# A change to a kernel

A Trainium2 kernel in Tile. Each change is traced through the code before it is run; then its result is given, and at the end why.

## The inputs

From the reference program:

~~~python
D_MODEL = 1024
BATCH = 1
SEQ = 512
DEPTH = 2
CHUNK = 64
N_MIXERS = 2
N_CONV_LAYERS = (DEPTH + 1) // 2
N_SSD_LAYERS = DEPTH // 2
N_MOD = 6
EPS = 1e-6
SC_WIDTH = 3
M_EXPAND = 2
M_D_INNER = M_EXPAND * D_MODEL
M_HEAD_DIM = 64
M_N_HEADS = M_D_INNER // M_HEAD_DIM
M_N_GROUPS = 8
M_HEADS_PER_GROUP = M_N_HEADS // M_N_GROUPS
M_D_STATE = 128
M_CONV_WIDTH = 4
M_CONV_DIM = M_D_INNER + 2 * M_N_GROUPS * M_D_STATE
M_IN_DIM = M_D_INNER + M_CONV_DIM + M_N_HEADS
SSD_CHUNK = CHUNK
D_FF = -(-8 * D_MODEL // (3 * 256)) * 256
DEPTH_2 = 1
PLE_DIM = 256
GM_WIDTH = 512
GM_GROUPS = 8
GM_CHUNK = 128
HG_HEADS = 4
HG_KEY = 128
HG_VAL = 128
HG_CHUNK = 64
HG_KW = HG_HEADS * HG_KEY
HG_VW = HG_HEADS * HG_VAL
IN_SPLITS = [GM_WIDTH, GM_WIDTH, HG_KW, HG_KW, HG_VW, HG_VW, D_MODEL, D_MODEL]
IN_COLS = sum(IN_SPLITS)
N_GROUPS = 4
EXP_PER_GROUP = 8
N_EXPERTS = N_GROUPS * EXP_PER_GROUP
TOP_K = 2
D_EXPERT = 512
MOE_BLOCK = 128
_drawn_inputs = setup_inputs
def setup_inputs(seed=0):
    out = dict(first_inputs(seed))
    for name, value in second_inputs(seed + 1).items():
        if name != "x":
            out[name + "_2"] = value
    return out
def setup_inputs(seed=0):
    import zlib
    import numpy as np
    out = dict(_drawn_inputs(seed))
    spreads = {}
    factors = {'m_conv_b': 3.434,
     'm_norm_g': 93.281,
     'gm_ln_g_2': 37.984,
     'gm_ln_b_2': 63.894,
     'hg_lb_param_2': 8.0,
     'hg_norm_g_2': 3.04,
     'g_ple_2': 20.112,
     'gm_b_sp_2': 3.502}
    for name, (base, spread) in spreads.items():
        noise = np.random.default_rng([zlib.crc32(name.encode()), seed]).standard_normal(out[name].shape)
        drawn = base * np.exp(spread * noise) if base else spread * noise
        out[name] = __import__('jax').numpy.asarray(drawn.astype(out[name].dtype))
    for name, factor in factors.items():
        out[name] = (out[name] * factor).astype(out[name].dtype)
    return out
~~~

## The kernel

This version passes the check below. Parts that the changes do not touch are left out, as marked.

~~~python
from contextlib import ExitStack, contextmanager
import numpy as np
import concourse.bass as bass
import concourse.tile as tile
from concourse import mybir
from concourse.bass import ds
FT = mybir.dt.float32
FR = mybir.dt.float32r
I32 = mybir.dt.int32
AF = mybir.ActivationFunctionType
OP = mybir.AluOpType
PSUM = bass.MemoryType.PSUM
S = 512
D = 1024
KT = 8
FFT = 22
EPS = 1e-6
HALF = (slice(0, 256), slice(256, 512))
FULL = (slice(0, 512),)
# ... lines 20 to 45 left out
    r["f_in"] = np.stack([tiled(w) for w in i["f_w_in"]])
    r["f_out"] = np.stack([tiled(w) for w in i["f_w_out"]])
# ... lines 48 to 70 left out
class Block:
    def __init__(self, k, pp, pos, held):
        self.k, self.pp = k, pp
        nc = k.nc
        oh = k.temp("ooh", 256).rearrange("p (c s) -> p c s", c=4)
        nc.vector.tensor_tensor(oh, k.iota64[:, None, :].to_broadcast([128, 4, 64]),
                                pos[:, 0, :, None].to_broadcast([128, 4, 64]), op=OP.is_equal)
        ohr = k.temp("oohr", 256).bitcast(FR).rearrange("p (c s) -> p c s", c=4)
        nc.vector.tensor_copy(ohr, oh)
        xt, self.yh, self.yl = [t[:64] for t in held]
        po = k.psa("poo")
        for c in range(4):
            nc.tensor.transpose(po[:64, c * 128:(c + 1) * 128], oh[:, c], k.ident)
        self.OT = pp.tile([128, S], FR, name="OT", tag="OT", bufs=2)[:64]
        nc.vector.tensor_copy(self.OT, po[:64])
        pgc = k.psa("pogc")
# ... lines 87 to 92 left out
        for dh in range(2):
            ps = k.pp.tile([128, S], FT, name="mm", tag="mm", bufs=MMB)
            for c in range(4):
                for n, ht in enumerate((k.hth, k.htl)):
                    nc.tensor.matmul(ps[:64], ohr[:, c], ht[c][dh], start=c == 0 and n == 0, stop=c == 3 and n == 1)
            nc.scalar.activation(xt[:, dh * 512:(dh + 1) * 512], ps[:64], AF.Copy, scale=self.gc[:, 1:2])
        self.xg = k.temp("oxg").rearrange("p (k s) -> p k s", k=8)
        px = k.psa("pox")
# ... lines 101 to 103 left out
    def first(self, w1, w3):
        self.at = self.k.expert_in(self.pp, w1, w3, lambda kt: self.xg[:, kt])
    def second(self, dh, w2):
        nc, gc = self.k.nc, self.gc[:, 0:1]
        ps = self.k.pp.tile([128, S], FT, name="mm", tag="mm", bufs=MMB)[:64]
        for f in range(4):
            nc.tensor.matmul(ps, self.at[:, f], w2(f), start=f == 0, stop=f == 3)
        o = slice(dh * 512, (dh + 1) * 512)
        nc.scalar.activation(self.yh[:, o], ps, AF.Copy, scale=gc)
        nc.vector.scalar_tensor_tensor(self.yl[:, o], ps, gc, self.yh[:, o].bitcast(FT), op0=OP.mult, op1=OP.subtract)
    def third(self):
        self.k.combine([(self.yh, self.yl, self.OT)], FULL[0])
class Kernel:
    def __init__(self, tc, a, dbg=None):
        self.tc, self.nc, self.a, self.dbg = tc, tc.nc, a, dbg or {}
        self.ctx = ExitStack()
        self.sq_ring = None
    def pool(self, name, **kw):
        return self.ctx.enter_context(self.tc.tile_pool(name=name, bufs=1, **kw))
    def setup(self):
        nc, tc = self.nc, self.tc
        self.cp = self.pool("consts")
        self.wp = self.pool("weights")
        self.ap = self.pool("acts")
        self.dp = self.pool("scratch", space=bass.MemoryType.DRAM)
        self.tctx = ExitStack()
        self.tp = self.tctx.enter_context(tc.tile_pool(name="tmp", bufs=1, reuse_waits="tile"))
        self.pp = self.pool("psum", space=PSUM)
# ... lines 132 to 134 left out
        jp = self.tp.tile([128, 256], FT, name="jp", tag="th", bufs=TH)[:, :128].bitcast(I32)
# ... lines 136 to 151 left out
    def v(self, name, j=None, n=1):
        lo, hi = _V[name]
        if j is None:
# ... lines 155 to 160 left out
    def dump(self, name, aps):
        if name in self.dbg:
            for j, t in enumerate(aps):
                self.nc.sync.dma_start(self.dbg[name][j], t if t.dtype == FT else t.bitcast(FT))
    def ada_start(self, pp):
        nc = self.nc
        cb = pp.tile([128, D], FT, name="cb")
        c = self.a["c"]
        nc.sync.dma_start(cb, bass.AP(tensor=c.tensor, offset=c.offset, ap=[[0, 128], [1, D]]))
        nc.scalar.activation(cb, cb, AF.Silu)
        self.cb = cb
    def ada_col(self, j):
        nc = self.nc
        w = self.wp.tile([128, 1024], FT, name="w32", tag="w32", bufs=W32)
# ... lines 175 to 198 left out
    def rsqrt_dve(self, v):
# ... lines 200 to 204 left out
        for _ in range(NI):
# ... lines 206 to 211 left out
    def sq_add(self, acc, src, first, eng=0):
        nc = self.nc
        n = src.shape[-1]
        if first:
            nc.scalar.activation(acc, src, AF.Square)
            return
        sq = self.half("sq")[:, :n] if n <= 256 else self.temp("sq", n)
        nc.scalar.activation(sq, src, AF.Square)
        (nc.gpsimd if eng else nc.vector).tensor_tensor(acc, acc, sq, op=OP.add)
    def rstd(self, accs, scale=1.0, bcast=True, dve=False):
        nc = self.nc
        accs = accs if type(accs) is list else [accs]
        q = accs[0].shape[-1] // 128
        ps = self.psa("nps")
        for j in range(q):
            for i, acc in enumerate(accs):
# ... lines 228 to 230 left out
        r = self.rsqrt_dve(v) if dve else self.rsqrt(v)
        return self.to_all(r) if bcast else r
    def square_sums(self, n, plan):
        accs, out = {}, []
        def add(k, src):
            e = plan[k]
            if e == "m" or e not in accs:
                acc = self.half("sq")[:, :n] if e == "m" else self.tp.tile([128, 256], FT, name="acch", tag="acch", bufs=NA)[:, :n]
                self.nc.scalar.activation(acc, src, AF.Square)
                accs[e] = acc
                out.append(acc)
            else:
                sq = self.half("sq")[:, :n]
                self.nc.scalar.activation(sq, src, AF.Square)
                {"d": self.nc.vector, "p": self.nc.gpsimd}[e].tensor_tensor(accs[e], accs[e], sq, op=OP.add)
            return out
        return add
    def to_all(self, r):
        q = r.shape[-1]
        pb = self.psa("npb")[:, :q * 128]
        for j in range(q):
            self.nc.tensor.transpose(pb[:, j * 128:(j + 1) * 128], r[:, j:j + 1].to_broadcast([128, 128]), self.ident)
        return pb
    def weight(self, src, k, whole=False, dst=None, eng=None):
        nc = self.nc
        w = self.wp.tile([128, 8, 128], FT, name="w32", tag="w32", bufs=W32)
        nc.sync.dma_start(w[:, :k], src)
        pool, bufs, x = self.wp, WHL, ""
        if self.extra:
            self.nw += 1
            if self.nw % (WHL + EX) >= WHL:
                pool, bufs, x = self.extra, EX, "x"
        wh, wl = dst or [pool.tile([128, 8, 128], FR, name=n, tag=n, bufs=bufs) for n in ("wh" + x, "wl" + x)]
        nc.scalar.activation(wh[:, :k], w[:, :k], AF.Copy)
        (eng or nc.vector).tensor_tensor(wl[:, :k], w[:, :k], wh[:, :k].bitcast(FT), op=OP.subtract)
        if whole:
            return wh, wl
        return [(wh[:, j], wl[:, j]) for j in range(k)]
    def mm(self, out, w, x, sl, ks=None):
        nc, n = self.nc, len(w)
        for k in range(n) if ks is None else ks:
            (wh, wl), (xh, xl) = w[k], x[k]
            nc.tensor.matmul(out, wh, xh[:, sl], start=k == 0, stop=False)
            nc.tensor.matmul(out, wh, xl[:, sl], start=False, stop=False)
            nc.tensor.matmul(out, wl, xh[:, sl], start=False, stop=k == n - 1)
    def mtile(self, w, x, sl):
        n = sl.stop - sl.start
        ps = self.pp.tile([128, S], FT, name="mm", tag="mm", bufs=MMB)[:, :n]
        self.mm(ps, w, x, sl)
        return ps
    def split(self, dst, src, eng=None):
        h, l = dst
        self.nc.scalar.activation(h, src, AF.Copy)
        (eng or self.nc.vector).tensor_tensor(l, src, h.bitcast(FT), op=OP.subtract)
    def pair(self, tag, bufs, pool=None):
        pool = pool or self.ap
        return (pool.tile([128, S], FR, name=tag + "h", tag=tag + "h", bufs=bufs),
                pool.tile([128, S], FR, name=tag + "l", tag=tag + "l", bufs=bufs))
    def temp(self, name, n=S):
        return self.tpool.tile([128, S], FT, name=name, tag="tmp", bufs=self.tbufs)[:, :n]
    def half(self, name):
        if self.sq_ring and name == "sq":
            return self.sq_ring()
        return self.tp.tile([128, 256], FT, name=name, tag=name, bufs=TH if name == "th" else SQ)
    @contextmanager
    def phase(self, name, tmp=0):
        with self.tc.tile_pool(name=name, bufs=1, reuse_waits="tile") as pp:
            if tmp:
                self.tpool, self.tbufs = pp, tmp
            yield pp
    def q8(self, name, dt=FT):
        return self.qp.tile([128, 4, S], dt, name=name, tag="q8", bufs=Q8)
    def later(self, n):
        for _ in range(n):
            if self.todo:
                self.todo.pop(0)()
    def psa(self, name):
        return self.pp.tile([128, S], FT, name=name, tag="aux", bufs=8 - MMB)
    def first_norm(self, h, A, Sh):
        for sl in HALF:
# ... lines 311 to 314 left out
    def modulate(self, r, sl, h, A, Sh, each=None):
        nc = self.nc
        n = sl.stop - sl.start
        for kt in range(KT):
            t = self.half("th")[:, :n]
            nc.vector.scalar_tensor_tensor(t, self.x[kt][:, sl], A[:, kt:kt + 1], r, op0=OP.mult, op1=OP.mult)
            hh, hl = h[kt]
            if Sh is None:
                nc.scalar.activation(hh[:, sl], t, AF.Copy)
                nc.vector.tensor_tensor(hl[:, sl], t, hh[:, sl].bitcast(FT), op=OP.subtract)
                if each:
                    each(kt, t)
            else:
                nc.scalar.activation(hh[:, sl], t, AF.Identity, bias=Sh[:, kt:kt + 1])
                nc.vector.scalar_tensor_tensor(hl[:, sl], t, Sh[:, kt:kt + 1], hh[:, sl].bitcast(FT),
                                               op0=OP.add, op1=OP.subtract)
    def residual(self, r, sl, s, y):
        nc = self.nc
        n = sl.stop - sl.start
        B, add = self.modB[:, s], self.square_sums(n, SP[s])
        for kt in range(KT):
            t = self.half("th")[:, :n]
# ... lines 337 to 340 left out
    def new_h(self):
        return [self.pair("h", 8) for _ in range(KT)]
    def out_and_norm(self, pp, weights, x, s, prev, skew, nxt):
        nc = self.nc
        y = prev or [pp.tile([128, S], FT, name="y", tag="y", bufs=8) for _ in range(KT)]
        acc = self.tp.tile([128, S], FT, name="accy", tag="accy", bufs=1)
        accs = [acc[:, HALF[0]], acc[:, HALF[1]]]
        def done(m, ps, sl):
            if prev:
                nc.vector.tensor_tensor(y[m][:, sl], ps, y[m][:, sl], op=OP.add)
                src = y[m][:, sl]
            else:
                nc.scalar.activation(y[m][:, sl], ps, AF.Copy)
                src = y[m][:, sl]
            self.sq_add(acc[:, sl], src, m == 0, m in YP[s])
        ws = {}
# ... lines 357 to 360 left out
        for m in range(n_full, KT):
            ws[m] = weights[m]()
            done(m, self.mtile(ws[m], x, HALF[0]), HALF[0])
        h = self.new_h()
        for half in (0, 1):
            sl = HALF[half]
            if half:
                for m in range(n_full, KT):
                    done(m, self.mtile(ws[m], x, sl), sl)
            with self.tc.high_priority():
                r = self.rstd(accs[half])
# ... lines 372 to 375 left out
    def first_steps(self, pp, ms):
        nc, a = self.nc, self.a
        acc = self.tp.tile([128, S], FT, name="accy", tag="accy", bufs=1)
        for kt in range(KT):
            for i, sl in enumerate(HALF):
# ... lines 381 to 384 left out
        h, ws, ps = self.new_h(), [], []
        for kt in range(KT):
# ... lines 387 to 392 left out
            t = self.temp("t")
            nc.vector.scalar_tensor_tensor(t, self.x[kt], A, r, op0=OP.mult, op1=OP.mult)
            nc.scalar.activation(h[kt][0], t, AF.Identity, bias=Sh)
            nc.vector.scalar_tensor_tensor(h[kt][1], t, Sh, h[kt][0].bitcast(FT), op0=OP.add, op1=OP.subtract)
            for i in range(len(ws)):
                self.mm(ps[i], ws[i], h, FULL[0], (kt,))
            if kt < len(ms):
                ws.append(self.weight(a["a_in"][ms[kt]], 8, eng=nc.gpsimd))
                ps.append(self.pp.tile([128, S], FT, name="mm", tag="mm", bufs=MMB) if kt < 4 else self.psa("mma"))
                self.mm(ps[kt], ws[kt], h, FULL[0], range(kt + 1))
        return h, ps
    def conv_mixer(self, pp, skew, nxt):
        nc, a = self.nc, self.a
        u = []
        tiles = [m for j in range(KT) for m in (8 + j, 16 + j, j)]
        h, ahead = self.first_steps(pp, tiles[:6])
        for j in range(KT):
            cv = pp.tile([128, S + 2], FT, name="cv", tag="cv", bufs=2)
            nc.gpsimd.memset(cv[:, 0:2], 0.0)
            u.append(self.pair("hid", KT, pp))
            if j >= 2:
                ws = [self.weight(a["a_in"][m], 8) for m in tiles[3 * j:3 * j + 3]]
            self.later((0, 0, 2, 5, 5, 5, 5, 4)[j])
            product = lambda i: ahead[3 * j + i] if j < 2 else self.mtile(ws[i], h, FULL[0])
            pc = product(0)
            c = self.temp("cc")
            nc.scalar.activation(c, pc, AF.Copy)
            pv = product(1)
            nc.vector.tensor_tensor(cv[:, 2:], c, pv, op=OP.mult)
            t = self.temp("cu")
            k = lambda w: self.v("a_conv", 8 * w + j)
            nc.vector.tensor_scalar(t, cv[:, :S], k(0), None, op0=OP.mult)
            nc.vector.scalar_tensor_tensor(t, cv[:, 1:1 + S], k(1), t, op0=OP.mult, op1=OP.add)
            nc.vector.scalar_tensor_tensor(t, cv[:, 2:], k(2), t, op0=OP.mult, op1=OP.add)
            pb = product(2)
            nc.vector.tensor_tensor(t, t, pb, op=OP.mult)
            self.split(u[j], t)
# ... lines 430 to 437 stand in the diff
            hid = []
            pend = []
            def gu(j, ws, o, sl):
                n = sl.stop - sl.start
                pg = self.mtile(ws[0], h, sl)
                g = self.temp("g", n)
                nc.scalar.activation(g, pg, AF.Silu)
                pu = self.mtile(ws[1], h, sl)
                t = self.temp("gu", n)
                nc.vector.tensor_tensor(t, g, pu, op=OP.mult)
                self.split((o[0][:, sl], o[1][:, sl]), t)
# ... lines 449 to 454 stand in the diff
                    pend.append((j, ws, o))
                    gu(j, ws, o, HALF[0])
                    if j == lead - 1:
                        for q in pend:
# ... lines 459 to 464 stand in the diff
            first = y is None
            if first:
                y = [pp.tile([128, S], FT, name="y", tag="y", bufs=8) for _ in range(KT)]
            for m in range(KT):
                ps = self.mtile(wt(m), hid, FULL[0])
                if first:
                    nc.scalar.activation(y[m], ps, AF.Copy)
                else:
                    nc.vector.tensor_tensor(y[m], ps, y[m], op=OP.add)
    def ssd_dt(self, pp, h):
        nc = self.nc
        w = self.half("th").rearrange("p (k m) -> p k m", k=8)
        nc.sync.dma_start(w, self.a["m_dt"])
        wh, wl = [self.half("sq").bitcast(FR).rearrange("p (k m) -> p k m", k=8) for _ in range(2)]
        self.split((wh, wl), w)
        ws = [(wh[:, k], wl[:, k]) for k in range(8)]
        ps = [self.psa("pdt") for _ in HALF]
        for i, sl in enumerate(HALF):
            p = ps[i][:32, :256]
            self.mm(p, ws, h, sl)
        v = self.temp("dv")[:32]
        for i, sl in enumerate(HALF):
            nc.scalar.activation(v[:, sl], ps[i][:32, :256], AF.Identity, bias=self.v("dt_bias")[:32])
        e = self.temp("de")[:32]
        nc.scalar.activation(e, v, AF.Abs)
        nc.scalar.activation(e, e, AF.Exp, scale=-1.0)
        u = self.temp("du")[:32]
        nc.vector.tensor_scalar(u, e, 1.0, None, op0=OP.add)
        nc.vector.scalar_tensor_tensor(e, u, -1.0, e, op0=OP.add, op1=OP.subtract)
        nc.scalar.activation(u, u, AF.Ln)
        nc.vector.tensor_tensor(u, u, e, op=OP.subtract)
# ... lines 496 to 502 left out
        pt = self.psa("pdtt")
# ... lines 504 to 509 left out
        flat = dta.rearrange("p c h -> p (c h)")
        pcs = self.psa("pcs")
        nc.tensor.matmul(pcs[:, :128], self.triu, flat, start=True, stop=True)
        nc.tensor.matmul(pcs[:, 128:256], self.ones, flat, start=True, stop=True)
# ... lines 514 to 517 left out
        nc.vector.tensor_tensor(self.dte, tot, self.cs, op=OP.subtract)
# ... lines 519 to 521 left out
        pct = self.psa("pct")
# ... lines 523 to 528 left out
    def conv4(self, pp, tail, m, ps, sl, out):
# ... lines 530 to 536 left out
        nc.scalar.activation(cpad[:, 3:3 + n], ps, AF.Copy)
        if n < S and not o:
            nc.gpsimd.tensor_copy(tail, cpad[:, n:n + 3])
        t = self.temp("ct", n)
        k = lambda w: self.v("m_conv", 32 * w + m)
        nc.scalar.activation(t, ps, AF.Identity, scale=k(3), bias=self.v("m_conv_b", m))
        for w in (2, 1, 0):
            nc.vector.scalar_tensor_tensor(t, cpad[:, w:w + n], k(w), t, op0=OP.mult, op1=OP.add)
        nc.scalar.activation(out[:, sl], t, AF.Silu)
    def ssd_group(self, pp, g, t):
# ... lines 547 to 549 left out
        pcb = self.psa("pcb")
# ... lines 551 to 557 left out
        pbt = self.psa("pbt")
# ... lines 559 to 562 left out
        nc.scalar.activation(btok, pbt[:, :384], AF.Copy)
        acc = self.tp.tile([128, S], FT, name="accy", tag="accy", bufs=1)
        gys = []
        for jj in range(2):
            j = 2 * g + jj
            hs = slice(2 * j, 2 * j + 2)
            xs, zs = t["xs"][jj], t["z"][jj]
# ... lines 570 to 572 left out
            G = pp.tile([128, 2, S], FT, name="G", tag="G", bufs=1)
            for hh in range(2):
                for c in range(4):
                    sl = slice(c * 128, (c + 1) * 128)
                    nc.vector.tensor_scalar(G[:, hh, sl], csb[:, hh, sl], self.cs[:, c, 2 * j + hh:2 * j + hh + 1], 0.0,
                                            op0=OP.subtract, op1=OP.min)
# ... lines 579 to 582 left out
            pxt = self.psa("pxt")
            for c in range(4):
                sl = slice(c * 128, (c + 1) * 128)
                nc.tensor.transpose(pxt[:, sl], xs[:, sl], self.ident)
# ... lines 587 to 591 left out
            pst = self.psa("pst")
# ... lines 593 to 596 left out
            dst = pst[:, :384].rearrange("p (c h d) -> p c h d", c=3, h=2)
            nc.scalar.activation(st[:, 0], dst[:, 0], AF.Copy)
            for c in (1, 2):
                nc.vector.tensor_tensor(st[:, c], st[:, c - 1], self.cdec[:, c, hs, None].to_broadcast([128, 2, 64]), op=OP.mult)
                nc.vector.tensor_tensor(st[:, c], dst[:, c], st[:, c], op=OP.add)
            py = self.psa("py")
# ... lines 603 to 609 left out
            gy = xs
            nc.vector.scalar_tensor_tensor(gy, xs, self.v("m_d", j), py, op0=OP.mult, op1=OP.add)
# ... lines 612 to 618 left out
            gys.append(gy)
        r = self.rstd(acc, 4.0, dve=PD[0])
        out = []
        for jj in range(2):
# ... lines 623 to 625 left out
            if g < 6:
                o = self.pair("u", 4, pp)
            else:
                o = [pp.tile([128, S], FR, name="u", tag=n, bufs=b)
                     for n, b in ((("xs", 4), ("z", 2))[g - 6], (("B", 2), ("C", 2))[jj])]
            self.split(o, u)
            out.append(o)
        return out
    def ssd_mixer(self, pp, h, nxt):
        nc, a = self.nc, self.a
        y, ks = None, []
        def tile_of(g, kind, q):
            m = {"B": 16 + g, "C": 24 + g, "xs": 2 * g + q, "z": None}[kind]
            out = pp.tile([128, S], FT, name=kind, tag=kind, bufs=4 if kind == "xs" else 2)
            n = 6 * g + order.index((kind, q))
            w = self.weight(a["m_in"][2 * g + q if kind == "z" else 16 + m], 8, eng=nc.gpsimd if n in SE else None,
                            dst=[pp.tile([128, 8, 128], FR, name="wx", tag=t, bufs=b) for t, b in (("csb", CSB), ("G", 1))]
                            if n == 5 and SL == 6 else None)
            tail = pp.tile([128, 3], FT, name="tail", tag="tail", bufs=6)
            def part(sl):
                ps = self.mtile(w, h, sl)
                if kind == "z":
                    nc.scalar.activation(out[:, sl], ps, AF.Silu)
# ... lines 649 to 651 left out
        order = [("B", 0), ("C", 0), ("xs", 0), ("xs", 1), ("z", 0), ("z", 1)]
        def scan(g, t):
            ks.extend(self.ssd_group(pp, g, t))
        def step(st, last=False):
# ... lines 656 to 658 left out
            def wt(m):
                if m // 2 not in cache:
                    cache[m // 2] = self.weight(a["m_out"][st, m // 2], 8)
# ... lines 662 to 664 left out
            first = y is None
# ... lines 666 to 673 left out
        for g in range(8):
            t, parts = {"xs": [], "z": []}, []
            lead = SL if g == 0 else 0
# ... lines 677 to 696 left out
        return step(3, last=True)
# ... lines 698 to 701 left out
        same = self.temp("same", 128)
# ... lines 703 to 706 left out
        nc.vector.tensor_tensor(self.ublk, same, self.triu, op=OP.mult)
        self.lblk = pp.tile([128, 128], FT, name="lblk")
        nc.vector.tensor_tensor(self.lblk, same, self.ublk, op=OP.subtract)
# ... lines 710 to 714 left out
    def tok_weights(self, kind, pool=()):
        out = []
        for q in range(4):
            w = self.weight(self.a["z_tok"][kind, q].rearrange("p k (m c) -> p (k m) c", c=128), 8, whole=True,
                            eng=self.nc.gpsimd if q in pool else None)
            out += [tuple(t.rearrange("p (k m) c -> p k (m c)", k=2)[:, j] for t in w) for j in range(2)]
        return out
    def tok_major(self, kind, h, done, lead=False):
        nc = self.nc
        ws = self.tok_weights(kind, TE if lead else ())
        groups = [(0, 1), (2, 3)] if lead else [(0, 1, 2, 3)]
        for cs in groups:
            ps = {c: self.pp.tile([128, S], FT, name="mm", tag="mm", bufs=MMB) for c in cs}
# ... lines 728 to 737 left out
    def mixer2(self, pp, h):
# ... lines 739 to 742 left out
        mx = self.temp("mx")
        nc.vector.tensor_tensor(mx, p0, p1, op=OP.max)
# ... lines 745 to 747 left out
        nc.vector.tensor_tensor(mx, p0, p1, op=OP.add)
        nc.vector.reciprocal(mx, mx)
        nc.vector.tensor_tensor(p0, p0, mx, op=OP.mult)
# ... lines 751 to 759 left out
        self.tok_major(1, h, forget, lead=True)
# ... lines 761 to 820 left out
        for c in range(4):
# ... lines 822 to 824 left out
            s1 = state[0]
# ... lines 826 to 853 left out
        wsp = self.wtile("w32", [128, 8, 128], FT, "wsp")
# ... lines 855 to 914 left out
    def mixer2_out(self, pp, mg):
# ... lines 916 to 930 left out
        def rows(half, m):
            if m % 4 == 0:
                pt[half] += [self.pp.tile([128, S], FT, name="mm", tag="mm", bufs=MMB) for _ in range(2)]
# ... lines 934 to 937 left out
        ws = {}
# ... lines 939 to 944 left out
        for half, sl in enumerate(HALF):
# ... lines 946 to 965 left out
        self.slot = {}
# ... lines 967 to 978 left out
    def route_first(self, pp, ahead):
# ... lines 980 to 989 left out
                arena.append(self.wtile("w32", [128, 1024], FT, "arena"))
# ... lines 991 to 996 left out
        def first(vals, mx, n):
# ... lines 998 to 1038 left out
    def route_rest(self, pp, sm, cb, red, gl, gm, m1, m2, oh1, oh2, A, rk, striu):
# ... lines 1040 to 1075 left out
        of = pp.tile([32, 32], FT, name="of")
        TS(of, self.iota[:32, :32], plc[:32], None, op0=OP.is_equal)
        self.of = pp.tile([32, 32], FR, name="ofr")
# ... lines 1079 to 1108 left out
        t2 = sm(32)
        TS(t2, pw[:, :32], float(EX0), -64.0, op0=OP.is_lt, op1=OP.mult)
        TT(room, room, t2, op=OP.add)
        TS(t2, pw[:, :32], float(32 - N4), -32.0, op0=OP.is_ge, op1=OP.mult)
        TT(room, room, t2, op=OP.add)
        TS(room, room, 128.0, None, op0=OP.add)
        on = lambda r: r[:, None, :].to_broadcast([128, 4, 32])
# ... lines 1116 to 1130 left out
        t2 = sm(4, 32)
        TT(t2, rk, on(room), op=OP.subtract)
        nc.vector.scalar_tensor_tensor(osp, on(base[:, 0]), 64.0, t2, op0=OP.mult, op1=OP.add)
        TS(t2, t2, 0.0, None, op0=OP.is_ge)
        nc.vector.scalar_tensor_tensor(osp, osp, 1.0, t2, op0=OP.add, op1=OP.mult)
# ... lines 1136 to 1144 left out
    def expert_in(self, pp, w1, w3, x):
        nc = self.nc
        ps = self.pp.tile([128, S], FT, name="mm", tag="mm", bufs=MMB)
# ... lines 1148 to 1156 left out
        at = self.temp("at64", 256).rearrange("p (f s) -> p f s", f=4)
# ... lines 1158 to 1167 left out
    def wtile(self, tag, shape, dt, name):
        return self.wp.tile(shape, dt, name=name, tag=tag, bufs=W32 if tag == "w32" else WHL)
    def gather(self, groups):
        nc, n = self.nc, 128 * len(groups)
        oh = self.wtile("wh", [128, 4, 2, 128], FR, "oh")
# ... lines 1173 to 1177 left out
        xg = [self.wtile("w32", [128, 4, 256], FT, "xg") for _ in range(2)]
        for k2 in range(4):
            pgx = self.pp.tile([128, S], FT, name="mm", tag="mm", bufs=MMB)
# ... lines 1181 to 1197 left out
        ps = self.psa("pgr")
# ... lines 1199 to 1205 left out
    def src(self, n, e):
# ... lines 1207 to 1221 left out
                w[i, k] = self.wtile(("wl", "wh")[(i if g[1] > 1 else k) % 2], [128, 2, S], FT, "ew2")
# ... lines 1223 to 1226 left out
    def experts(self, pp, ahead):
        nc, a = self.nc, self.a
        late = None
        flat = [g for gs in ORDER for g in gs]
        for groups in ORDER:
# ... lines 1232 to 1238 left out
            for gi, g in enumerate(groups):
# ... lines 1240 to 1243 left out
                ps = {n: self.pp.tile([128, S], FT, name="mm", tag="mm", bufs=MMB) for n in (1, 3)}
# ... lines 1245 to 1254 left out
                g1, t = self.temp("eg"), self.temp("et")
                nc.scalar.activation(g1, ps[1], AF.Silu, scale=rs)
                nc.vector.scalar_tensor_tensor(t, ps[3], rs, g1, op0=OP.mult, op1=OP.mult)
                pt = self.psa("pat")
                for f in range(4):
                    nc.tensor.transpose(pt[:, f * 128:(f + 1) * 128], t[:, f * 128:(f + 1) * 128], self.ident)
                at = pp.tile([128, 4, 128], FT, name="at", tag="at", bufs=1)
                nc.scalar.activation(at.rearrange("p f s -> p (f s)"), pt, AF.Copy)
                sel = pp.tile([32, 128], FR, name="sel", tag="sel", bufs=1)
                nc.vector.tensor_copy(sel.rearrange("p (e s) -> p e s", e=m), self.of[:, p0:p0 + m, None].to_broadcast([32, m, w0]))
                pos = self.psa("pos")
                nc.tensor.matmul(pos, sel, self.catT, start=True, stop=True)
                OT = pp.tile([128, S], FR, name="OT", tag="OT", bufs=2)
                nc.vector.tensor_scalar(OT, pos, self.slot[w0], None, op0=OP.is_equal)
                w2s, pl = [], self.ple_in() if g == flat[-1] else None
                for dh in range(3):
# ... lines 1271 to 1274 left out
                    if dh < 2:
                        w2s.append(ahead.pop((g, dh)) if (g, dh) in ahead else self.load_out(g, dh) if g == flat[-1] else self.out_ahead(g, dh))
                yh = self.wtile("wh", [128, 1024], FR, "yh")
                yl = self.wtile("wl", [128, 1024], FR, "yl")
                for dh in range(2):
                    w2 = w2s[dh]
                    ps = self.pp.tile([128, S], FT, name="mm", tag="mm", bufs=MMB)
                    for f in range(4):
                        for i in range(m):
                            nc.tensor.matmul(ps[rows[i]], at[:, f, rows[i]], w2(i, f), start=f == 0, stop=f == 3)
                    o = slice(dh * 512, (dh + 1) * 512)
                    nc.scalar.activation(yh[:, o], ps, AF.Copy, scale=gc)
                    nc.vector.scalar_tensor_tensor(yl[:, o], ps, gc, yh[:, o].bitcast(FT), op0=OP.mult, op1=OP.subtract)
                if g == flat[-1]:
                    return [(yh, yl, OT)], ([self.q8("pl") for _ in range(2)], *plw)
# ... lines 1290 to 1293 left out
    def spill(self, pp, ahead, e):
        nc = self.nc
        self.held = (self.wtile("w32", [128, 1024], FT, "oxt"), self.wtile("wh", [128, 1024], FR, "yh"),
                     self.wtile("wl", [128, 1024], FR, "yl"))
        self.jb = pp.tile([128, 1], FT, name="jb")
        nc.vector.memset(self.jb, -64.0)
        ew = [self.q8("ew") for _ in range(2)]
# ... lines 1301 to 1311 left out
    def overflow(self, pp, e, ew):
        nc, a = self.nc, self.a
        inb = self.temp("inb", 128).rearrange("p (c e) -> p c e", c=4)
        rel = self.temp("rel", 128).rearrange("p (c e) -> p c e", c=4)
        nc.vector.tensor_scalar(rel, self.osp, self.jb, None, op0=OP.subtract)
# ... lines 1317 to 1321 left out
        nc.vector.tensor_reduce(pos[:, 0], rel, axis=mybir.AxisListType.X, op=OP.add)
        nc.vector.tensor_reduce(pos[:, 1], inb, axis=mybir.AxisListType.X, op=OP.add)
# ... lines 1324 to 1327 left out
        def ld(n, half):
            if (n, half) not in w:
                w[n, half] = next(it)
                nc.sync.dma_start(w[n, half], a[n][ds(e, 1), half].rearrange("o p k c -> (o p) k c"))
            return w[n, half]
        block.first(lambda kt: ld("w1", kt // 4)[:, kt % 4], lambda kt: ld("w3", kt // 4)[:, kt % 4])
# ... lines 1334 to 1339 left out
    def combine_tile(self, ys, sl, d):
        nc, n = self.nc, len(ys)
        ps = self.psa("pcm")[:, :sl.stop - sl.start]
        for i, (yh, yl, OT) in enumerate(ys):
            for p, y in enumerate((yh, yl)):
                nc.tensor.matmul(ps, y[:, d * 128:(d + 1) * 128], OT[:, sl], start=i == 0 and p == 0, stop=i == n - 1 and p == 1)
        nc.vector.tensor_tensor(self.x[d][:, sl], self.x[d][:, sl], ps, op=OP.add)
    def ple_in(self):
        a = self.a
        p = self.weight(a["pT"].rearrange("p k (a c) -> p (k a) c", c=128), 8, whole=True)
        x = [tuple(t.rearrange("p (k a) c -> p k (a c)", k=2)[:, k] for t in p) for k in range(2)]
        w = self.weight(a["w_ple"][0], 8)
        yield
        yield x, w + self.weight(a["w_ple"][1], 8)
    def ple(self, q, x, w):
        out = []
        for m in range(KT):
            ps = self.mtile(w[2 * m:2 * m + 2], x, FULL[0])
            out.append(q[m // 4][:, m % 4])
            self.nc.scalar.activation(out[-1], ps, AF.Copy)
        return out
    def gate_raw(self):
        raw = []
        for i in range(4):
            raw.append(self.q8("ew"))
            self.nc.sync.dma_start(raw[i].rearrange("p (m k) c -> p m (k c)", m=2),
                                   self.a["w_pg"][2 * i:2 * i + 2].rearrange("m p k c -> p m (k c)"))
        return raw
    def gate_weight(self, raw, m):
        nc = self.nc
        w = raw[m // 2][:, 2 * (m % 2):2 * (m % 2) + 2].rearrange("p k c -> p (k c)")
        if m not in WQ:
            wh, wl = self.wtile("wh", [128, 1024], FR, "wg"), self.wtile("wl", [128, 1024], FR, "wg")
        else:
            t = self.q8("wg", FR).rearrange("p (s k) c -> p s (k c)", s=2)
            wh, wl = t[:, 0], t[:, 1]
        nc.scalar.activation(wh, w, AF.Copy)
        (nc.gpsimd if m in GP else nc.vector).tensor_tensor(wl, w, wh.bitcast(FT), op=OP.subtract)
        return [(wh[:, k * 128:(k + 1) * 128], wl[:, k * 128:(k + 1) * 128]) for k in range(8)]
    def tail(self, pp, last, pl):
        nc, a = self.nc, self.a
        h = self.new_h()
        raw = self.gate_raw()
        if EW:
            scratch = [self.tp.tile([128, 4, S], FT, name="ewx", tag="ewx", bufs=EW).rearrange("p a (b c) -> p (a b) c", c=256)
                       for _ in range(EW)]
            pieces = iter([t[:, i] for t in scratch for i in range(8)])
            if EW == 2:
                ring = [next(pieces) for _ in range(SQT)]
                self.sq_ring = lambda: ring.append(ring.pop(0)) or ring[-1]
        acc_of = (lambda: next(pieces)) if EW else lambda: self.tp.tile([128, 256], FT, name="acch", tag="acch", bufs=NA)
        def more(m, sl, acc):
            self.combine_tile(last, sl, m)
            x, g = self.x[m][:, sl], self.v("g_ple", m)
            nc.scalar.activation(h[m][0][:, sl], x, AF.Copy, scale=g)
            nc.vector.scalar_tensor_tensor(h[m][1][:, sl], x, g, h[m][0][:, sl].bitcast(FT), op0=OP.mult, op1=OP.subtract)
            self.sq_add(acc, x, m == 0, AE)
        def norm(acc):
            r = self.half("th") if not EW else next(pieces)
            nc.scalar.activation(r, self.rstd(acc), AF.Copy)
            return r
        def gated(m, sl, r, acc):
            ps = self.mtile(ws[m], h, sl)
            g = self.temp("pg", 256)
# ... lines 1404 to 1407 left out
            if m == KT - 1:
                sq = self.half("sq")
# ... lines 1410 to 1420 left out
        ws, acc = {}, acc_of()
        for m in range(KT):
            more(m, HALF[0], acc)
            if m == W1:
                for j in range(W0):
                    ws[j] = self.gate_weight(raw, j)
        r0 = norm(acc)
        pl = self.ple(*pl)
        for m in range(W0, W2):
            ws[m] = self.gate_weight(raw, m)
        acc, ga = acc_of(), acc_of()
        for m in range(KT):
            if m not in ws:
                ws[m] = self.gate_weight(raw, m)
            sq = gated(m, HALF[0], r0, ga)
            for d in MA[m]:
                more(d, HALF[1], acc)
        r1 = norm(acc)
        self.dump("xe", self.x)
        if OL == 0:
            out(HALF[0], ga, sq)
        gb = acc_of()
        for m in range(KT):
            sq1 = gated(m, HALF[1], r1, gb)
            if m == OL - 1:
                out(HALF[0], ga, sq)
        out(HALF[1], gb, sq1)
    def run(self, start=0, stop=99):
        nc = self.nc
        self.setup()
        self.todo = []
# ... lines 1452 to 1459 stand in the diff
                        f()
                    h = self.new_h()
                    self.first_norm(h, *self.next_mod(first))
                self.todo += self.ada_gate(first)
                for s in range(first + 1, 4):
                    self.todo += self.ada_in(s) + self.ada_gate(s)
                if start == 0:
                    with self.phase("conv", 2) as pp:
                        self.extra, self.nw = pp, NWC
                        h = self.conv_mixer(pp, CS, self.next_mod(1))
                    self.dump("x00", self.x)
                    with self.phase("ffn0", TMP) as pp:
                        self.extra, self.nw = pp, NW
# ... lines 1473 to 1478 stand in the diff
                self.extra = None
                h = self.ssd_mixer(pp, h, self.next_mod(3))
# ... lines 1481 to 1488 stand in the diff
                return
        if start == 5:
            self.load_x()
            h = self.new_h()
            self.first_norm(h, self.v("g_mix"), None)
        self.extra = None
        self.tctx.close()
        with self.phase("q8") as self.qp:
            if start <= 5:
                with self.phase("tmp") as self.tp, self.phase("mix", TMP) as pp:
                    self.lg = self.cp.tile([128, 4, 36], FT, name="lg")
                    self.rc = self.cp.tile([128, 4], FT, name="rc")
                    mg = self.mixer2(pp, h)
                    self.counters(self.qp)
                    self.dump("merged", [t[0] for t in mg])
                    self.mixer2_out(pp, mg)
                self.dump("xm", self.x)
            with self.phase("moe", TMP if EW < 2 else 3) as pp:
                self.reg, self.tp, self.ne = {}, pp, 0
                g0 = ORDER[0][0]
                ahead = {**self.in_ahead(g0), **{(g0, dh): self.out_ahead(g0, dh) for dh in range(2)}}
                def first():
                    self.xg = self.gather(ORDER[0])
# ... lines 1512 to 1517 stand in the diff
NW = -1
NW1 = -1
NWC = -1
EX0 = 2
N1 = 2
N4 = 16
_P = [(0, 2)] + [(4 + 2 * i, 2) for i in range(6)]
_S = [(2, 1), (3, 1)]
_Q = [(16 + 4 * i, 4) for i in range(4)]
ORDER = [[_P[0]], [_Q[0], _S[0]], [_P[1], _Q[1]], [_S[1], _P[2]], [_Q[2], _P[3]], [_P[4], _Q[3]], [_P[5], _P[6]]]
NB = 20
PSPL = 1
WO = 0
GP = ()
EW = 2
SQT = 4
LJ = [0] + [3] * 21
TE = (0, 1, 2)
SE = (1, 3, 5)
FE = [(0, 1, 2, 3, 4, 5)] * 2
# ... lines 1538 to 1564 left out
W32 = 4
WHL = 5
TMP = 4
TH = 5
SQ = 4
MMB = 4
HID = 8
CSB = 1
# ... lines 1573 to 1587 left out
~~~

## The check

Each version is built for the chip and then run in the instruction-level simulator with its race detector on. The run must end, and the outputs must be finite and agree with the reference within bounds. A version can fail by a data race, a semaphore race, a deadlock, NaN or inf, wrong values, a read of memory that it has not written, or a refusal by the build. The simulator fills memory that was never written with NaN and refuses most reads of bytes that still belong to an earlier tile. Tile gives a tile its slot at its first write; tiles of one tag take their slots in the order in which the code first writes them, while other ready work may be reordered; a deadlock over slots is found when the kernel is built.

## Change 1, to the kernel above

~~~diff
--- before.py
+++ after.py
@@ -430,8 +430,88 @@
         self.dump("bu", [t[0] for t in u])
         return self.out_and_norm(pp, [lambda m=m: self.weight(a["a_out"][m], 8) for m in range(KT)],
                                  u, 0, None, skew, nxt)
+    def seven_x(self, pp, h, raw):
+        nc = self.nc
+        out = []
+        for q in range(4):
+            (ah, al), (bh, bl) = h[q], h[4 + q]
+            a, b = raw[q], raw[4 + q]
+            nc.vector.tensor_tensor(a, ah.bitcast(FT), al.bitcast(FT), op=OP.add)
+            nc.vector.tensor_tensor(b, bh.bitcast(FT), bl.bitcast(FT), op=OP.add)
+            b11, b12, b21, b22 = a[:, HALF[0]], a[:, HALF[1]], b[:, HALF[0]], b[:, HALF[1]]
+            sub = lambda o, x, y: nc.vector.tensor_tensor(o, x, y, op=OP.subtract)
+            sub(b11, b12, b11)
+            sub(b12, b22, b12)
+            sub(b22, b22, b11)
+            sub(b21, b21, b22)
+            p, r = [self.pair("tx", 8, pp) for _ in range(2)]
+            self.split(p, a)
+            self.split(r, b)
+            at = lambda t, i: tuple(z[:, HALF[i]] for z in t)
+            out.append({"b11": at(h[q], 0), "b21": at(h[4 + q], 0), "b22": at(h[4 + q], 1),
+                        "t1": at(p, 0), "t3": at(p, 1), "t2": at(r, 1), "t4": at(r, 0)})
+        return out
+    def form(self, src):
+        nc = self.nc
+        if self.fslot is None:
+            self.fslot = [self.wp.tile([128, 8, 128], FR, name=n, tag=n, bufs=WHL) for n in ("wh", "wl")]
+            o = [t[:, :4] for t in self.fslot]
+        else:
+            o = [t[:, 4:] for t in self.fslot]
+            self.fslot = None
+        self.split(o, src)
+        return [(o[0][:, k], o[1][:, k]) for k in range(4)]
+    def seven(self, srcs, xs):
+        nc = self.nc
+        w = [self.wp.tile([128, 8, 128], FT, name="w32", tag="w32", bufs=W32) for _ in range(2)]
+        for t, src in zip(w, srcs):
+            nc.sync.dma_start(t, src)
+        a11, a12, a21, a22 = w[0][:, :4], w[0][:, 4:], w[1][:, :4], w[1][:, 4:]
+        bank = lambda n: (self.psa(n) if n == "my" else self.pp.tile([128, S], FT, name=n, tag="mm", bufs=MMB))[:, :256]
+        X, Z, Y = bank("mx"), bank("mz"), bank("my")
+        def product(o, ws, name, first, last):
+            for k in range(4):
+                (wh, wl), (xh, xl) = ws[k], xs[k][name]
+                nc.tensor.matmul(o, wh, xh, start=first and k == 0, stop=False, skip_group_check=True)
+                nc.tensor.matmul(o, wh, xl, start=False, stop=False, skip_group_check=True)
+                nc.tensor.matmul(o, wl, xh, start=False, stop=last and k == 3, skip_group_check=True)
+        def kept(ps):
+            t = self.half("th")
+            nc.scalar.activation(t, ps, AF.Copy)
+            return t
+        flat = lambda t: t.rearrange("p k c -> p (k c)")
+        f = self.form(a11)
+        s1 = self.temp("s1").rearrange("p (k c) -> p k c", k=4)
+        nc.vector.tensor_tensor(s1, a21, a22, op=OP.add)
+        product(X, f, "b11", True, False)
+        f = self.form(s1)
+        nc.vector.tensor_tensor(a21, a11, a21, op=OP.subtract)
+        nc.vector.tensor_tensor(a11, s1, a11, op=OP.subtract)
+        c1 = kept(X)
+        product(Z, f, "t1", True, False)
+        f = self.form(a11)
+        nc.vector.tensor_tensor(a11, a12, a11, op=OP.subtract)
+        p5 = kept(Z)
+        product(X, f, "t2", False, False)
+        f = self.form(a11)
+        u2 = kept(X)
+        product(Z, f, "b22", False, True)
+        f = self.form(a21)
+        g = self.temp("g")
+        nc.vector.tensor_tensor(g[:, HALF[1]], Z, u2, op=OP.add)
+        product(X, f, "t3", False, False)
+        f = self.form(a12)
+        u3 = kept(X)
+        product(Y, f, "b21", True, True)
+        f = self.form(a22)
+        nc.vector.tensor_tensor(g[:, HALF[0]], Y, c1, op=OP.add)
+        u1 = u3
+        nc.gpsimd.tensor_tensor(u1, u3, p5, op=OP.add)
+        product(X, f, "t4", False, True)
+        return g, X, u1
     def ffn(self, pp, i, h, lead, skew, nxt):
         nc, a = self.nc, self.a
+        xs, self.fslot = None, None
         parts = (range(0, 8), range(8, 15), range(15, 22))
         y = None
         for p, js in enumerate(parts):
@@ -449,6 +529,16 @@
             for j in js:
                 o = self.pair("hid", HID, pp)
                 hid.append(o)
+                if j >= lead and i in SEVEN:
+                    if xs is None:
+                        xs = self.seven_x(pp, h, [pp.tile([128, S], FT, name="y", tag="y", bufs=8) for _ in range(KT)])
+                    self.later(LJ[j])
+                    g, u0, u1 = self.seven((a["f_in"][i, j], a["f_in"][i, FFT + j]), xs)
+                    nc.scalar.activation(g, g, AF.Silu)
+                    nc.vector.tensor_tensor(g[:, HALF[0]], g[:, HALF[0]], u0, op=OP.mult)
+                    nc.vector.tensor_tensor(g[:, HALF[1]], g[:, HALF[1]], u1, op=OP.mult)
+                    self.split(o, g)
+                    continue
                 ws = [self.weight(a["f_in"][i, m], 8, eng=nc.gpsimd if j < lead and 2 * j + (m != j) in FE[i] else None) for m in (j, FFT + j)]
                 self.later(LJ[j])
                 if p == 0 and j < lead:
@@ -459,6 +549,7 @@
                             gu(*q, HALF[1])
                 else:
                     gu(j, ws, o, FULL[0])
+            self.fslot = None
             wt = lambda m, js=js: self.weight(a["f_out"][i, m][:, js.start:js.stop], len(js))
             if p == 2:
                 return self.out_and_norm(pp, [lambda m=m: wt(m) for m in range(KT)], hid, 2 * i + 1, y, skew, nxt)
@@ -1452,8 +1543,8 @@
         self.nw, self.extra = 0, None
         if start <= 2:
             first = 0 if start == 0 else 2
-            with self.phase("ada") as ap:
-                self.ada_start(ap)
+            with ExitStack() as ada:
+                self.ada_start(ada.enter_context(self.phase("ada")))
                 self.load_x()
                 if first:
                     for f in self.ada_in(first):
@@ -1473,6 +1564,7 @@
                         h = self.ffn(pp, 0, h, FL, FS, self.next_mod(2))
                     self.dump("x01", self.x)
                 self.later(999)
+                ada.close()
             if stop <= 2:
                 return
             with self.phase("ssd", 3) as pp:
@@ -1481,8 +1573,8 @@
             self.dump("x10", self.x)
             if stop <= 3:
                 return
-            with self.phase("ffn1", TMP) as pp:
-                self.extra, self.nw = pp, NW1
+            with self.phase("ffn1", 3) as pp:
+                self.extra, self.nw = None, NW1
                 h = self.ffn(pp, 1, h, FL, FS, (self.v("g_mix"), None))
             self.dump("x11", self.x)
             if stop <= 4:
@@ -1512,6 +1604,7 @@
                 self.route(pp, first)
                 self.tail(pp, *self.experts(pp, ahead))
 NI = 3
+SEVEN = (1,)
 PD = (1, 1, 1)
 RF = 1
 SL = 6
~~~

### Trace

1. Hunks in order.
- New `seven_x`: eight raw fp32 tiles (tag `y`), eight pairs of tags `txh`/`txl`, and reads of `h`.
- New `form`: one `wh`/`wl` tile pair is shared by two calls through `self.fslot`.
- New `seven`: two `w32` tiles, PSUM banks X and Z (tag `mm`) and Y (tag `aux`), four `th` halves, and temps `s1` and `g`.
- `ffn`: sets `xs, self.fslot`, adds a branch for `j >= lead and i in SEVEN`, and clears `fslot` after each part.
- `run`: the ada phase moves onto an ExitStack that is closed after `self.later(999)`. In ffn1, `TMP` (4) becomes 3 and `self.extra` goes from `pp` to `None`.
- `SEVEN = (1,)`.

2. Is the algebra right? In `seven_x`, b11 becomes B12−B11 = T1, b12 becomes B22−B12 = T3, b22 becomes B22−T1 = T2, and b21 becomes B21−T2 = −T4. The dictionary takes t1 from p half 0, t3 from p half 1, t2 from r half 1 and t4 from r half 0. These match. The untouched b11, b21 and b22 come from `h` itself.
In `seven`, s1 = A21+A22, a21 becomes A11−A21 = S3, a11 becomes s1−A11 = S2 and then A12−S2 = S4. X collects P1, S2·T2, S3·T3 and A22·(−T4), which is C21. Z collects S1·T1 and S4·B22, so Z+u2 is C12. Y+c1 is P2+P1 = C11. u3+p5 is C22. The return `g, X, u1` is gate, up half 0 and up half 1, as the caller uses it.

3. Are in-place overwrites taken before their reads? `form(a11)` precedes `subtract(a11, s1, a11)`; `form(a11)` for S2 precedes the overwrite by S4. a12 is read for S4 and later formed unchanged, and a22 stays unchanged. Tile orders these by access history, so no value is lost.

4. Are the partial sums sound in PSUM? X has `start` only at P1, k=0; Z only at P5; Y only at P2. The PSUM page of the Trainium skill says a matmul without `first_mm` adds where the bit is set, and the copies by ScalarE do not alter bits. Each tile is a full 2 KiB bank, so no other group clears it. Every `kept` is in code before the next product on that bank, and Tile serialises it. Z+u2, Y+c1 and g·u0 have one PSUM input each; the GpSimd add has u3 and p5, both in SBUF. Operand rules hold.

5. Can `form` read unwritten bytes? Call 1 writes columns :4 and returns those; call 2 writes 4: and returns those. Seven calls per trip are odd, so trip 2 begins on the second half. Part 1 has 7 trips, 49 calls, and leaves one half unwritten; `self.fslot = None` drops it and nothing reads it. That closes.

6. Ring depth of the new branch. `th` has TH=5, four per trip; a next trip's c1 takes the fifth, and p5 takes a slot that the old trip has freed: u2's is free after `g[:, HALF[1]]`, c1's after `g[:, HALF[0]]`. `mm` has MMB=4, two per trip. `temp` has 3: s1 dies at S2, g dies at the split. `w32` has 4, two per trip. Raw `y` tiles are all written and read before the part's `y` list is first written. `tx` has eight pairs for eight calls. No cycle appears here.

7. The ada stack: `ada.close()` comes after the last todo at the same depth where the `with` formerly ended, so cb remains live for every column. Nothing changes.

8. Space: `tx` adds 16 tiles of 2 KiB, 32 KiB; dropping the extras and one temp returns some. The constants pool, NA and EX are not all printed, so the total cannot be formed. It stays open, with a risk of a refusal.

9. What went with `self.extra = None`? In `weight`, with extra set, `if self.nw % (WHL + EX) >= WHL` sends weights to `whx`/`wlx`. With NW1 = −1, the first weight gets nw = 0, so weights 0–4 use the five `wh`/`wl` slots and the sixth, nw = 5, goes to an extra slot. Now every weight uses `wh`/`wl`, with WHL = 5. How many must be live together?

10. The lead section: for j < lead, `pend.append((j, ws, o))` keeps both weights, `gu(j, ws, o, HALF[0])` runs, and only at `j == lead - 1` does `for q in pend: ... gu(*q, HALF[1])` use them again. So 2·lead pairs are live at once. `j >= lead` keeps the new branch away from these trips, so they still use `weight`. FL is in left-out lines. Printed evidence: `FE = [(0, 1, 2, 3, 4, 5)] * 2` is tested as `j < lead and 2 * j + (m != j) in FE[i]`; entries 4 and 5 matter only if lead is at least 3. The start value −1, which puts the sixth weight exactly in the extra pool, fits lead 3 as well. In the ssd mixer, whose extra is None, the sixth weight (`n == 5 and SL == 6`) gets a private `dst`, again because five slots cannot hold six.

11. Lead 3 by hand. j=0: weights 0, 1 in slots 0, 1. j=1: 2, 3. j=2: gate weight in slot 4; the up weight needs a sixth slot. Slot 0 is freed only after `gu(0, ..., HALF[1])`. Could reordering run that early? Its gate product writes an `mm` tile, and tiles of one tag are first written in code order: the `mm` tile of j=2's up product, HALF[0], comes before it. That tile's first write is a matmul reading the sixth weight. Sixth weight waits for slot 0; slot 0 waits for gu(0, HALF[1]); that waits for the sixth weight's product. The cycle is closed, whatever the data timing, and it concerns slots, so the build finds it. With lead 2, four weights would fit and this does not occur.

12. The same loss touches `out_and_norm`, where `ws[m]` holds the skewed weights for the second half. FS is not printed, so no count is made; it would fail likewise only above five.

13. Weighing: the arithmetic, PSUM accumulation and ring reuse of the new product close. The fault expected is the removed extra weight slots against a lead that keeps six weights, met at build as a slot deadlock, resting on FL being 3. Behind it stands a space refusal. If FL is 2 and space fits, the riskiest access is `product(X, ...)` after `kept(X)`, closed by Tile's same-bank ordering, and a pass would follow. The forecast is a deadlock.

Verdict before the run: it deadlocks (chance of passing: 27 in 100).

### Result

The version deadlocked.

~~~text
DeadlockException: Deadlock detected!
Tile wh_9544 (needed by I-9546, InstActivation from kernel.py::264) is waiting for a slot of tag 'wh' (without tag= or offset=, a tile's tag is its name) of pool 'weights' (bufs=5); all of that tag's slots are held by wh_9398, wh_9404, wh_9468, wh_9474, wh_9538.
Tile w32_9976 (needed by I-9978, InstDMACopy from kernel.py::468) is waiting for a slot of tag 'w32' (without tag= or offset=, a tile's tag is its name) of pool 'weights' (bufs=4); all of that tag's slots are held by w32_9542, w32_9838, w32_9839, w32_9975.
If the tiles on a line above must be live at the same time, raise bufs= for their tag or give some of them another tag.
  line 1674, in kernel: with tile.TileContext(nc) as tc:
~~~

## Trying a fix

Steps 9 to 11 found it: wh_9398, wh_9404, wh_9468, wh_9474 and wh_9538 are five lead weights in 'wh' (bufs=5), and wh_9544 is the sixth. Tile w32_9976 queues behind its raw tile w32_9542. The skewed weights of step 12 have lost the same room.

~~~diff
--- before.py
+++ after.py
@@ -513,4 +513,5 @@
         nc, a = self.nc, self.a
         xs, self.fslot = None, None
+        spare = lambda: [self.wp.tile([128, 8, 128], FR, name="wx", tag="w32", bufs=W32) for _ in range(2)] if i in SEVEN else None
         parts = (range(0, 8), range(8, 15), range(15, 22))
         y = None
@@ -540,5 +541,6 @@
                     self.split(o, g)
                     continue
-                ws = [self.weight(a["f_in"][i, m], 8, eng=nc.gpsimd if j < lead and 2 * j + (m != j) in FE[i] else None) for m in (j, FFT + j)]
+                ws = [self.weight(a["f_in"][i, m], 8, eng=nc.gpsimd if j < lead and 2 * j + (m != j) in FE[i] else None,
+                                  dst=spare() if j == lead - 1 and m != j else None) for m in (j, FFT + j)]
                 self.later(LJ[j])
                 if p == 0 and j < lead:
@@ -551,5 +553,6 @@
                     gu(j, ws, o, FULL[0])
             self.fslot = None
-            wt = lambda m, js=js: self.weight(a["f_out"][i, m][:, js.start:js.stop], len(js))
+            wt = lambda m, js=js: self.weight(a["f_out"][i, m][:, js.start:js.stop], len(js),
+                                              dst=spare() if p == 2 and m == KT - 1 else None)
             if p == 2:
                 return self.out_and_norm(pp, [lambda m=m: wt(m) for m in range(KT)], hid, 2 * i + 1, y, skew, nxt)
~~~

The sixth weight takes two of the four `w32` slots for its halves, its raw tile a third, all first written in that order, so `wh` and `wl` hold only five and no bytes are added. The last skewed weight gets the same room, which covers a likely skew of up to six. Later trips still find two `w32` slots. A larger skew or looser values in the seven-product form could still fail. Chance of passing: 72 in 100.

The patched version deadlocked.

~~~text
DeadlockException: Deadlock detected!
Tile wh_13080 (needed by I-13082, InstActivation from kernel.py::264) is waiting for a slot of tag 'wh' (without tag= or offset=, a tile's tag is its name) of pool 'weights' (bufs=5); all of that tag's slots are held by wh_12922, wh_12952, wh_12984, wh_13016, wh_13048.
Tile wx_13143 (needed by I-13147, InstTensorTensor from kernel.py::265) is waiting for a slot of tag 'w32' of pool 'weights' (bufs=4); all of that tag's slots are held by w32_13078, w32_13110, w32_13144, wx_13142.
If the tiles on a line above must be live at the same time, raise bufs= for their tag or give some of them another tag.
  line 1677, in kernel: with tile.TileContext(nc) as tc:
~~~

### A second try, on top of the first

The first fault is gone; the first patch fell short in `out_and_norm`, where its guess of six skewed weights was too low. The ids rise with m: wh_12922, wh_12952, wh_12984, wh_13016 and wh_13048 are likely m = 0 to 4, wh_13080 with w32_13078 is m = 5, w32_13110 is m = 6, and wx_13142, wx_13143 and w32_13144 are m = 7. So all eight stay for the second half, likely a skew of 8. Five fit in 'wh', and 'w32' (bufs=4) cannot hold two raw tiles, a third and both halves. Room for three more is needed. The eight `tx` pairs are dead once j = 21 is multiplied; two pairs hold one seven-block weight. Six pairs serve m = 5 to 7 without touching the skew or adding bytes.

~~~diff
--- before.py
+++ after.py
@@ -452,4 +452,14 @@
                         "t1": at(p, 0), "t3": at(p, 1), "t2": at(r, 1), "t4": at(r, 0)})
         return out
+    def late_weight(self, pp, src, n):
+        w = self.wp.tile([128, 8, 128], FT, name="w32", tag="w32", bufs=W32)
+        self.nc.sync.dma_start(w[:, :n], src)
+        out = []
+        for q in range(0, n, 4):
+            c = min(4, n - q)
+            o = [t.rearrange("p (k c) -> p k c", c=128)[:, :c] for t in self.pair("tx", 8, pp)]
+            self.split(o, w[:, q:q + c])
+            out += [(o[0][:, k], o[1][:, k]) for k in range(c)]
+        return out
     def form(self, src):
         nc = self.nc
@@ -553,8 +563,9 @@
                     gu(j, ws, o, FULL[0])
             self.fslot = None
-            wt = lambda m, js=js: self.weight(a["f_out"][i, m][:, js.start:js.stop], len(js),
-                                              dst=spare() if p == 2 and m == KT - 1 else None)
+            wt = lambda m, js=js: self.weight(a["f_out"][i, m][:, js.start:js.stop], len(js))
             if p == 2:
-                return self.out_and_norm(pp, [lambda m=m: wt(m) for m in range(KT)], hid, 2 * i + 1, y, skew, nxt)
+                late = lambda m: self.late_weight(pp, a["f_out"][i, m][:, js.start:js.stop], len(js))
+                return self.out_and_norm(pp, [lambda m=m: late(m) if i in SEVEN and m >= WHL else wt(m) for m in range(KT)],
+                                         hid, 2 * i + 1, y, skew, nxt)
             first = y is None
             if first:
~~~

Weights 0 to 4 fill the five `wh`/`wl` slots and weights 5 to 7 take six of eight `tx` pairs, whose last readers come earlier in the code, so no wait points forward. `w32` again holds only raw tiles, each free after its split. Products and their order stay the same, and the pools keep their size. What remains is a numeric bound that the deadlock has hidden. Chance of passing: 77 in 100.

The patched version passed the check.

The run confirms that six `tx` pairs give weights 5 to 7 the missing room, and that the space total and the bounds hold in the check; the patched version was not run on a chip. The patch cures both deadlocks and keeps the seven products. It gives up two `w32` staging slots in the lead trips: "`w32` again holds only raw tiles" is false there, since `dst=spare()` remains. The first try's "all first written in that order" is false too: `weight` first writes the raw tile by its DMA and only then the two halves. Both skews, six and 8, were guesses at left-out lines.

## Why change 1 failed

The deciding rule is in the code and the message: a tile of tag `wh` beyond `bufs=WHL` cannot start while none of the tiles in the ring can be released first.

Before the change, `self.extra = pp` and the branch `if self.nw % (WHL + EX) >= WHL` protected the lead section, by sending the overflow to a second ring.

The runs showed a second fault under the same rule. In `out_and_norm`, the loop `for m in range(n_full, KT)` keeps each `ws[m]` until the product of the second half. Those products come after `self.new_h()` and the first half, so the skewed weights must all have room together. The same extra ring had supplied it, and two tiles borrowed from `w32` were too few.

On a chip. The build stops while the instructions are being ordered, so no program exists and nothing reaches a chip.

The trace in hindsight. Step 11 decided it, with steps 9 and 10: five holders and a sixth waiting, as counted there.

Steps 10 and 11 took lead as 3 from `FE` and the start value −1, because FL stands in left-out lines. The six tile ids bear that out. Step 8 left the space open. The patched version passes with the same `tx` tiles, so that total fits there.

Step 12 suspected `out_and_norm` without a count, since FS is left out. The failing version's message does not reach that far; the first try's run does, and it deadlocks there. The fault that step 12 left as a condition was real. Step 13 was therefore wrong that a pass would follow if FL were 2 and the space fitted: the skewed weights overfill `wh` whatever the lead.

To carry over. When a change turns off an overflow pool, count at every place that used it how many tiles of the ordinary tag are held across a delayed second use, such as `pend` or the skewed `ws`, and compare each count with `bufs`.
